# A change to a kernel

A Trainium2 kernel in Tile for eight cores. Each change is traced through the code before it is run; then its result is given, and at the end why.

## The inputs

From the reference program:

~~~python
D_MODEL = 1024
BATCH = 1
SEQ = 512
DEPTH = 2
N_MIXERS = 2
N_SUB = 3
D_FF = 2816
MLSTM_HEADS = 8
MLSTM_DQK = D_MODEL // (2 * MLSTM_HEADS)
MLSTM_DV = D_MODEL // MLSTM_HEADS
MLSTM_CHUNK = 64
CONV_WIDTH = 4
MLSTM_QK_COLS = 2 * MLSTM_HEADS * MLSTM_DQK
MLSTM_V_COLS = MLSTM_HEADS * MLSTM_DV
MLSTM_PROJ = MLSTM_QK_COLS + 2 * MLSTM_V_COLS + 2 * MLSTM_HEADS
DIL_GROUPS = ((128, 1), (512, 4), (2048, 16))
N_GROUPS = len(DIL_GROUPS)
ATTN_HEADS = 8
ATTN_HEAD_DIM = D_MODEL // ATTN_HEADS
ATTN_PROJ = N_GROUPS * 3 * ATTN_HEADS * ATTN_HEAD_DIM
ALPHA = (2 * DEPTH) ** 0.25
BETA = (8 * DEPTH) ** -0.25
LN_EPS = 1e-5
RMS_EPS = 1e-6
N_MLSTM_LAYERS = (DEPTH + 1) // 2
N_ATTN_LAYERS = DEPTH // 2
kernel_name = 'hybrid_mlstm_dilated_attn_macaron_deepnorm_adaln'
~~~

The reference program's inputs, by name, type and shape, before any split over the cores:

~~~text
x: bfloat16 [1, 512, 1024]
c: bfloat16 [1, 1024]
ada_w: bfloat16 [2, 1024, 9216]
ada_b: bfloat16 [2, 9216]
ln_g: bfloat16 [2, 3, 1024]
ln_b: bfloat16 [2, 3, 1024]
ffn_w_in: bfloat16 [2, 2, 1024, 5632]
ffn_w_out: bfloat16 [2, 2, 2816, 1024]
mlstm_w_in: bfloat16 [1, 1024, 3088]
mlstm_gate_bias: bfloat16 [1, 16]
mlstm_conv_w: bfloat16 [1, 4, 1024]
mlstm_head_gain: bfloat16 [1, 1024]
mlstm_w_out: bfloat16 [1, 1024, 1024]
attn_w_in: bfloat16 [1, 1024, 9216]
attn_w_out: bfloat16 [1, 1024, 1024]
~~~

## The kernel

This version passes the check below. Parts that the changes do not touch are left out, as marked.

~~~python
import ml_dtypes
import numpy as np
from concourse import bass, mybir
F32 = mybir.dt.float32
BF = mybir.dt.bfloat16
I32 = mybir.dt.int32
OP = mybir.AluOpType
AF = mybir.ActivationFunctionType
AX = mybir.AxisListType
ALPHA = 4.0 ** 0.25
LN_EPS = 1e-5
RMS_EPS = 1e-6
NEG = -1.0e30
# ... lines 14 to 23 left out
def _consts():
    p = np.arange(128)[:, None]
    f = np.arange(128)[None, :]
    ident = (p == f).astype(np.float32)
    utri = (p <= f).astype(np.float32)
    m0 = np.concatenate([np.where(f >= p, 0, NEG), np.where(f <= p, 0, NEG)], 1)
    ms = []
    for d in (4, 16):
# ... lines 32 to 38 stand in the diff
        self.free = dict(P=0.0, V=0.0, S=0.0, G=0.0)
        self.limits = dict(limits)
        self.parked = []
        self.tasks = []
        self.n = 0
        self.now = 0.0
    def spawn(self, gen, ready, prio):
        self.n += 1
        self._step([gen, ready, prio, self.n, None], first=True)
    def event(self):
        return {"t": None}
    def fire(self, ev, dt=0.0):
        ev["t"] = self.now + dt
    def release(self, tag):
        self.limits[tag] += 1
    def _step(self, task, first=False):
        try:
            task[4] = next(task[0]) if first else task[0].send(self.now)
# ... lines 57 to 59 left out
    def run(self):
        while self.tasks:
            best = None
            for t in self.tasks:
                req = t[4]
                if req[0] == "wait":
# ... lines 66 to 81 left out
            if req[0] == "wait":
                t[1] = max(t[1], req[1]["t"])
                self.now = t[1]
            elif req[0] == "acq":
                self.limits[req[1]] -= 1
                self.now = t[1]
            else:
# ... lines 89 to 91 left out
                self.now = en + self.HOP
                t[1] = en + (0.0 if len(req) > 2 else self.HOP)
            self._step(t)
def kernel(tc, ins, outs):
    nc = tc.nc
# ... lines 97 to 107 stand in the diff
        def psA():
            return ps.tile([128, 2, 128], F32, name="pA", tag="pA", bufs=3)
        def psB():
            return ps.tile([128, 4, 128], F32, name="pB", tag="pB", bufs=2)
        def psC():
            return ps.tile([128, 512], F32, name="pC", tag="pX", bufs=3)
        def psS():
            return ps.tile([128, 512], F32, name="pC", tag="pX", bufs=3)
        ccr = wp.tile([128, 1], BF, name="ccr")
        dma(out=ccr[:], in_=ins["c"][0, :].rearrange("(p o) -> p o", o=1), allow_slow_non_contiguous=True)
        ident = wp.tile([128, 128], BF, name="ident")
        dma2(out=ident[:], in_=c_idb[:, :])
        adat = {}
        def load_ada(k):
# ... lines 122 to 124 left out
            for h in range(n):
                w = 24 // n
                dma(out=adat[k][:, w * h:w * h + w, :],
# ... lines 128 to 131 left out
        dma(out=x_sb[:], in_=ins["x"][0].rearrange("(c q) d -> c q d", c=4)[:, bass.ds(pid * 16, 16), :])
# ... lines 133 to 136 left out
        def load_ffn(i):
# ... lines 138 to 141 left out
            for k in range(8):
                dma(out=wi[i][:, k, :, :], in_=src[:, k, :, bass.ds(pid * 352, 352)])
            w2 = ins["ffn_w_out"][l, s]
            for m in range(3):
                M = 128 if m < 2 else 96
                dma(out=wo[i][0:M, m, :], in_=w2[128 * m:128 * m + M, :])
        wm = wp.tile([128, 8, 386], BF, name="wm")
        wmo = wp.tile([128, 1024], BF, name="wmo")
        brow = wp.tile([1, 2], BF, name="brow")
# ... lines 151 to 156 stand in the diff
            src = ins["mlstm_w_in"][0].rearrange("(k p) f -> p k f", p=128)
            dma(out=grow[4:5, :], in_=ins["mlstm_head_gain"][:, :])
            dma(out=grow[0:4, 0:64], in_=ins["mlstm_conv_w"][0, :, bass.ds(pid * 64, 64)])
            dma(out=grow[0:4, 64:128], in_=ins["mlstm_conv_w"][0, :, bass.ds(pid * 64 + 512, 64)])
            dma(out=wm[:, :, 0:64], in_=src[:, :, bass.ds(pid * 64, 64)])
            dma(out=wm[:, :, 64:128], in_=src[:, :, bass.ds(pid * 64 + 512, 64)])
            for h in range(2):
                for o in range(2):
                    dma(out=wm[:, 4 * h:4 * h + 4, 128 + 128 * o:256 + 128 * o],
                        in_=src[:, 4 * h:4 * h + 4, bass.ds(pid * 128 + 1024 * (o + 1), 128)])
            for t in range(2):
                dma(out=wm[:, :, 384 + t:385 + t], in_=src[:, :, bass.ds(pid + 3072 + 8 * t, 1)], allow_slow_non_contiguous=True)
# ... lines 169 to 174 stand in the diff
            for k in range(8):
                for j in range(0, 9, 3):
                    dma(out=wa[:, k, j:j + 3, :], in_=src[:, k, j:j + 3, bass.ds(pid * 128, 128)])
            dma(out=wao[:], in_=ins["attn_w_out"][0])
            dma(out=maskf[:], in_=c_mk[:, :])
        onesl = wp.tile([128, 128], BF, name="onesl")
        onesb = wp.tile([128, 128], BF, name="onesb")
        onesf = wp.tile([128, 128], F32, name="onesf")
        zrow = wp.tile([128, 128], F32, name="zrow")
# ... lines 184 to 186 left out
        mkT = wp.tile([64, 512], BF, name="mkT")
        mvR = wp.tile([128, 4, 129], BF, name="mvR")
        gcol = wp.tile([128, 4], F32, name="gcol")
        V.memset(onesb[:], 1.0)
        V.memset(onesl[:], 1.0 / 1024.0)
        V.memset(onesf[:], 1.0)
        V.memset(zrow[:], 0.0)
        V.memset(qkp[:, 0:3], 0.0)
        V.memset(mvR[:, :, 128:129], 1.0)
        pcol = wp.tile([128, 96], F32, name="pcol")
        acol = wp.tile([128, 144], F32, name="acol")
        palpha = wp.tile([128, 96], F32, name="palpha")
# ... lines 199 to 206 left out
        rsb = [[wp.tile([128, 8, 8, 16], BF, name=f"rs{i}_{c}") for c in range(4)] for i in range(2)]
        agb = [[wp.tile([128, 8, 8, 16], BF, name=f"ag{i}_{c}") for c in range(4)] for i in range(2)]
        orecv = [agb[0][c][:].rearrange("p R g r -> p R (g r)") for c in range(4)]
        xr = [[wp.tile([128, 8, 16], F32, name=f"xr{i}_{c}") for c in range(4)] for i in range(2)]
# ... lines 211 to 217 left out
        EM = Emit(dict(pA=3, pB=2, pX=3, snd=3, post=3, ffn=2, cell=3, att=2))
        ev_h = {(k, c): EM.event() for k in range(6) for c in range(4)}
        ev_m = [EM.event() for _ in range(6)]
        ev_par = EM.event()
        ev_in = {(k, c): EM.event() for k in range(6) for c in range(4)}
        for k in (1, 4):
            ev_in[(k, -1)] = EM.event()
            ev_in[(k, -1)]["t"] = 0.0
# ... lines 226 to 231 stand in the diff
            nxt = iter(list(cc.sems))
            load_ffn(0)
            load_ada(1)
# ... lines 235 to 247 left out
            def t_start():
                yield ("S", 1.5)
                warm = wp.tile([128, 1], F32, name="warm")
                S.activation(warm[:], onesf[:, 0:1], AF.Silu)
                yield ("S", 0.2)
                S.activation(cond[:], ccr[:], AF.Silu)
                EM.spawn(t_ada(0), 5.0, -5)
# ... lines 255 to 258 left out
            def t_x():
                yield ("acq", "pX")
                yield ("P", 0.5)
                px = psC()
                for g in range(8):
                    T.matmul(px[:, 64 * g:64 * g + 64], lhsT=x_sb[:, 128 * g:128 * g + 128], rhs=ident[0:64, 0:64], start=True, stop=True)
# ... lines 265 to 269 left out
            def t_param():
# ... lines 271 to 274 left out
                for l in range(2):
                    T.matmul(pp[:, 128 + 72 * l:200 + 72 * l], lhsT=arow[:, l, :], rhs=ident[0:72, 0:72], start=True, stop=True)
                yield ("V", 0.2)
                V.tensor_copy(acol[:], pp[:, 128:272])
                EM.fire(ev_par)
                yield ("V", 0.2)
                V.tensor_copy(pcol[:], pp[:, 0:96])
                EM.release("pX")
                yield ("V", 0.2)
                V.tensor_scalar(palpha[:], pcol[:, 0:96], ALPHA, None, op0=OP.mult)
            def t_conv():
                yield ("acq", "pX")
                yield ("P", 0.3)
                pp = psC()
                T.matmul(pp[:, 0:5], lhsT=grow[:], rhs=ident[0:5, 0:5], start=True, stop=True)
# ... lines 290 to 292 left out
                EM.release("pX")
                for j in range(4):
                    yield ("V", 0.15)
                    V.tensor_scalar(cdiag[:, j, :], ident[:], ccol[:, j:j + 1], None, op0=OP.mult)
                yield ("V", 0.4)
                V.tensor_scalar(wmo[:], wmo[:], ccol[:, 4:5], 0.5, op0=OP.mult, op1=OP.mult)
            def t_ada(k):
                yield ("acq", "pX")
                yield ("P", 0.7)
                pa = psS()
                for j in range(24):
                    T.matmul(pa[:, j:j + 1], lhsT=adat[k][:, j, :], rhs=cond[:], start=True, stop=True)
                yield ("V", 0.1)
                asb = sb.tile([128, 24], F32, name="asb", tag="asb", bufs=2)
                V.tensor_copy(asb[:], pa[:, 0:24])
# ... lines 308 to 314 stand in the diff
                m = wp.tile([128, 24], F32, name=f"mod{k}")
                V.tensor_reduce(m[:], arecv[k][:].rearrange("p r f -> p f r"), axis=AX.X, op=OP.add)
                yield ("V", 0.1)
                V.tensor_tensor(m[:], m[:], acol[:, 24 * k:24 * k + 24], op=OP.add)
                yield ("V", 0.1)
                A = wp.tile([128, 8], F32, name=f"A{k}")
                V.tensor_scalar(A[:], m[:, 8:16], 1.0, None, op0=OP.add)
                gt = wp.tile([128, 8], F32, name=f"gt{k}")
                w = 1.0 if k % 3 == 1 else 0.5
                yield ("V", 0.1)
                V.tensor_scalar(gt[:], m[:, 16:24], 1.0, w, op0=OP.add, op1=OP.mult)
                B = m[:, 0:8]
                if k:
                    yield ("V", 0.1)
                    Bt = wp.tile([128, 8], F32, name=f"B{k}")
                    V.tensor_tensor(Bt[:], lnb(k - 1), A[:], op=OP.mult)
                    yield ("V", 0.1)
                    V.tensor_tensor(A[:], lng(k - 1), A[:], op=OP.mult)
                    yield ("V", 0.1)
                    V.tensor_tensor(Bt[:], Bt[:], m[:, 0:8], op=OP.add)
                    B = Bt[:]
                mods[k] = (A[:], B, gt[:])
                EM.fire(ev_m[k])
            def send_h(k, c, h):
# ... lines 339 to 345 stand in the diff
                h1 = sb.tile([128, 8, 16], F32, name="h1", tag="h1", bufs=3)
                yield ("V", 0.21)
                V.tensor_tensor(h1[:], xT[:, :, c, :], bc(A), op=OP.mult)
                h = sb.tile([128, 8, 16], BF, name="h", tag="h", bufs=3)
                yield ("V", 0.21)
                V.tensor_tensor(h[:], h1[:], bc(B), op=OP.add)
                yield ("G", 0.15)
                send_h(0, c, h)
                yield ("G", 0.3)
                G.tensor_scalar(xr[0][c][:], xT[:, :, c, :], ALPHA, 0.0, op0=OP.mult, op1=OP.add)
            def t_out(k, c, wts, acts):
                yield ("acq", "snd")
                snd = sb.tile([128, 8, 8, 16], BF, name="snd", tag="snd", bufs=3)
                done = []
                def evac(hf, pb, ev):
                    yield ("S", 0.55)
                    S.activation(snd[:, :, 4 * hf:4 * hf + 4, :].rearrange("p d g r -> p g d r"),
                                 pb[:].rearrange("p g (d r) -> p g d r", d=8), AF.Copy)
                    EM.release("pB")
                    EM.fire(ev)
                for hf in range(2):
                    yield ("acq", "pB")
                    yield ("P", 0.267 * len(acts), 0)
                    pb = psB()
                    for s4 in range(4):
                        g = 4 * hf + s4
# ... lines 372 to 385 stand in the diff
                yield ("acq", "ffn")
                hT = agb[k % 2][c]
                acts = [None] * 3
                evs = []
                def act(m, M, pa, ev):
                    yield ("S", 0.22)
                    sg = sb.tile([128, 128], F32, name="sg", tag="sg", bufs=4)
                    S.activation(sg[0:M, :], pa[0:M, 0, :], AF.Silu)
                    yield ("V", 0.22)
                    a = sb.tile([128, 128], BF, name="act", tag="act", bufs=6)
                    V.tensor_tensor(a[0:M, :], sg[0:M, :], pa[0:M, 1, :], op=OP.mult)
                    acts[m] = a[0:M, :]
                    EM.release("pA")
                    EM.fire(ev)
                for m in range(3):
                    M = 128 if m < 2 else 96
                    yield ("acq", "pA")
                    yield ("P", 1.05, 0)
                    pa = psA()
                    for t in range(2):
# ... lines 406 to 412 stand in the diff
                yield from t_out(k, c, [wo[i][0:128, 0, :], wo[i][0:128, 1, :], wo[i][0:96, 2, :]], acts)
            def t_mlstm(c):
                k = 1
                yield ("wait", ev_h[(k, c)])
# ... lines 417 to 432 stand in the diff
                    pa = psA()
                    for kk in range(8):
                        T.matmul(pa[:, 0, :], lhsT=wm[:, kk, 0:128], rhs=hT[:, :, kk, :], start=kk == 0, stop=kk == 7)
                    yield ("S", 0.2)
                    S.activation(qkp[:, 3 + 128 * c:131 + 128 * c], pa[:, 0, :], AF.Copy)
                    if c:
                        yield ("wait", ev_conv[c - 1])
                    EM.fire(ev_conv[c])
                    yield ("P", 0.27)
                    for j in range(4):
                        T.matmul(pa[:, 1, :], lhsT=cdiag[:, j, :], rhs=qkp[:, 128 * c + j:128 * c + j + 128], start=j == 0, stop=j == 3)
                    yield ("S", 0.2)
                    th = sb.tile([128, 128], F32, name="cth", tag="cth", bufs=2)
                    S.activation(th[:], pa[:, 1, :], AF.Tanh, scale=0.5)
                    yield ("V", 0.25)
                    q = sb.tile([64, 128], BF, name="mq", tag="mq", bufs=4)
                    V.scalar_tensor_tensor(q[:], th[0:64, :], 1.0, pa[0:64, 1, :], op0=OP.add, op1=OP.mult)
# ... lines 450 to 514 stand in the diff
                    Cp = mst["C"]
# ... lines 516 to 559 stand in the diff
                yield ("acq", "pB")
                yield ("P", 0.07 * (c + 1))
                pS = psB()
                for tk in range(c + 1):
# ... lines 564 to 578 stand in the diff
                pn = psA()
# ... lines 580 to 624 stand in the diff
                yield from t_out(1, c, [wmo[:]], [yy[:]])
            def t_attn(c):
                k = 4
                yield ("wait", ev_h[(k, c)])
                yield ("acq", "cell")
                hT = agb[0][c]
                hc = sb.tile([128, 8, 128], BF, name="hc", tag="hc", bufs=3)
                yield ("V", 0.4, 0)
                V.tensor_copy(hc[:].rearrange("p g (R r) -> p g R r", R=8), hT[:].rearrange("p R g r -> p g R r"))
                qs = sb.tile([128, 3, 128], BF, name="aq", tag="aq", bufs=3)
                qev = []
                def ev(g, pa, e):
                    yield ("S", 0.2)
                    S.activation(qs[:, g, :], pa[:, 0, :], AF.Copy)
                    yield ("S", 0.2)
                    S.activation(kT[:, g, 128 * c:128 * c + 128], pa[:, 1, :], AF.Copy)
                    EM.release("pA")
                    EM.fire(e)
                for g in range(3):
                    yield ("acq", "pA")
                    yield ("P", 1.05, 0)
                    pa = psA()
                    for t in range(2):
# ... lines 648 to 654 stand in the diff
                for kk in range(8):
                    T.matmul(pv[:, 0:3, :], lhsT=hc[:, kk, :], rhs=wa[:, kk, 2::3, :], start=kk == 0, stop=kk == 7)
                vev = EM.event()
                def vcopy():
                    yield ("S", 0.45)
# ... lines 660 to 666 stand in the diff
                nt = sum(ns)
                yield ("acq", "att")
# ... lines 669 to 671 left out
                mev = []
                def score(g, e):
                    yield ("wait", qev[g])
                    if c:
                        yield ("wait", ev_ak[(c - 1, g)])
                    EM.fire(ev_ak[(c, g)])
                    yield ("acq", "pX")
                    n = 128 * ns[g]
                    yield ("P", 0.066 * ns[g])
                    pS = psC()
                    T.matmul(pS[:, 0:n], lhsT=qs[:, g, :], rhs=kT[:, g, 128 * (c + 1) - n:128 * (c + 1)], start=True, stop=True)
                    yield ("V", 0.1 + 0.135 * ns[g])
                    V.tensor_tensor_reduce(out=sc[:, offs[g]:offs[g] + ns[g], :].rearrange("p a b -> p (a b)"), in0=pS[:, 0:n], in1=maskf[:, mo[g]:mo[g] + n],
                                           scale=128.0 ** -0.5, scalar=-3.0e38, op0=OP.add, op1=OP.max, accum_out=mx[:, g:g + 1])
                    EM.release("pX")
# ... lines 687 to 693 stand in the diff
                V.tensor_reduce(mx[:, 3:4], mx[:, 0:3], axis=AX.X, op=OP.max, negate=True)
                yield ("S", 0.2 + 0.095 * nt)
                P = sb.tile([128, 10, 128], BF, name="aP", tag="aP", bufs=2)
                S.activation(P[:, 0:nt, :].rearrange("p a b -> p (a b)"), sc[:, 0:nt, :].rearrange("p a b -> p (a b)"), AF.Exp, bias=mx[:, 3:4], accum_out=mx[:, 4:5])
# ... lines 698 to 701 left out
                V.tensor_scalar(dg[:], ident[:], mx[:, 5:6], None, op0=OP.mult)
                PT = sb.tile([128, 10, 128], BF, name="aPT", tag="aPT", bufs=2)
                tev = []
                def pt_copy(b0, b1, pt, e, n):
                    if n % 2 == 0:
                        yield ("V", 0.1 + 0.135 * (b1 - b0))
                        V.tensor_copy(PT[:, b0:b1, :], pt[:, 0:128 * (b1 - b0)].rearrange("p (a b) -> p a b", b=128))
                    else:
                        yield ("S", 0.2 + 0.095 * (b1 - b0))
                        S.activation(PT[:, b0:b1, :], pt[:, 0:128 * (b1 - b0)].rearrange("p (a b) -> p a b", b=128), AF.Copy)
                    EM.release("pX")
                    EM.fire(e)
                for n, b0 in enumerate(range(0, nt, 4)):
                    b1 = min(nt, b0 + 4)
                    yield ("acq", "pX")
                    yield ("P", 0.07 * (b1 - b0), 0)
                    pt = psC()
# ... lines 719 to 725 stand in the diff
                EM.fire(ev_v4[c])
                for e in tev:
                    yield ("wait", e)
                yield ("acq", "pA")
                yield ("P", 0.07 * nt)
                po = psA()
                b = 0
                for g in range(3):
                    for j in range(ns[g]):
                        T.matmul(po[:, 0, :], lhsT=vR[:, c + 1 - ns[g] + j, g, :], rhs=PT[:, b, :], start=b == 0, stop=b == nt - 1)
# ... lines 736 to 738 left out
                S.activation(oT[:], po[:, 0, :], AF.Copy)
                EM.release("pA")
                EM.release("cell")
                EM.release("att")
                yield from t_out(4, c, [wao[:]], [oT[:]])
            def t_post(k, c):
                recv = rsb[k % 2][c]
                yield ("wait", ev_m[k])
                gt = mods[k][2]
                yield ("acq", "post")
                yield ("acq", "pX")
                yield ("P", 0.54)
                st = psS()
                for R in range(8):
                    T.matmul(st[:, 0:128], lhsT=ident[:], rhs=recv[:, R, :, :], start=R == 0, stop=R == 7)
                yield ("V", 0.24)
                z = sb.tile([128, 8, 16], F32, name="z", tag="z", bufs=3)
                V.tensor_tensor(z[:], st[:, 0:128].rearrange("p (g r) -> p g r", g=8), bc(gt), op=OP.mult)
# ... lines 757 to 780 left out
                if not last:
                    yield ("wait", ev_m[k + 1])
# ... lines 783 to 793 left out
                if not last:
# ... lines 795 to 800 left out
                    yield ("G", 0.15)
                    send_h(k + 1, c, h)
                    zn = sb.tile([128, 8, 16], F32, name="zn", tag="zn", bufs=3)
                    yield ("G", 0.36)
                    G.tensor_tensor(zn[:], zc[:], bs(y), op=OP.mult)
                    yield ("G", 0.36)
                    G.tensor_tensor(zn[:], zn[:], bc(palpha[:, 8 * k:8 * k + 8]), op=OP.mult)
                    yield ("G", 0.36)
                    G.tensor_tensor(xr[(k + 1) % 2][c][:], zn[:], bc(palpha[:, 48 + 8 * k:56 + 8 * k]), op=OP.add)
                    EM.release("post")
                else:
# ... lines 812 to 815 left out
                    V.tensor_tensor(ob[:].rearrange("p r g -> p g r"), zA[:], bc(B), op=OP.add)
                    yield ("acq", "pX")
                    yield ("P", 0.1)
                    pt = psC()
                    T.matmul(pt[:, 0:128], lhsT=ob[:].rearrange("p r g -> p (r g)"), rhs=ident[:], start=True, stop=True)
                    yield ("S", 0.2)
                    fs = sb.tile([128, 128], BF, name="fs", tag="fs", bufs=2)
                    S.activation(fs[:], pt[:, 0:128], AF.Copy)
                    EM.release("pX")
                    EM.release("post")
                    yield ("G", 0.15)
                    bcast(orecv[c], fs[:], agb[0][c][:], repeat="R p f -> S p R f")
                    dst = out[0, 128 * c:128 * c + 128, :].rearrange("(R r) (g p) -> (r g) R p", R=8, g=8)
                    dma(out=dst[:, 0:4, :], in_=orecv[c][:, 0:4, :])
                    dma(out=dst[:, 4:8, :], in_=orecv[c][:, 4:8, :])
            EM.spawn(t_start(), 3.0, -8)
            EM.spawn(t_param(), 7.5, -3)
# ... lines 833 to 839 stand in the diff
            print("EVH", " ".join("%d%d:%.0f" % (k, c, (ev_h[(k,c)]["t"] or 0)) for k in range(6) for c in range(4)))
~~~

## The check

Each version is built for the chip and then run in the instruction-level simulator with its race detector on. The run must end, and the outputs must be finite and agree with the reference within bounds. A version can fail by a data race, a semaphore race, a deadlock, NaN or inf, wrong values, a read of memory that it has not written, or a refusal by the build. The simulator fills memory that was never written with NaN and refuses most reads of bytes that still belong to an earlier tile. Tile gives a tile its slot at its first write; tiles of one tag take their slots in the order in which the code first writes them, while other ready work may be reordered; a deadlock over slots is found when the kernel is built.

## Change 1, to the kernel above

~~~diff
--- before.py
+++ after.py
@@ -32,7 +32,8 @@
         full = np.where((f - p) % d == 0, 0, NEG)
         caus = np.where(((f - p) % d == 0) & (f <= p), 0, NEG)
         ms.append(np.concatenate([full, full, full, caus], 1))
-    return ident, utri, np.concatenate([m0] + ms, 1).astype(ml_dtypes.bfloat16)
+    cmask = np.where(p <= f, 0, 1.0e30).astype(np.float32)
+    return ident, utri, cmask, np.concatenate([m0] + ms, 1).astype(ml_dtypes.bfloat16)
 class Emit:
     HOP = 0.14
     def __init__(self, limits):
@@ -97,11 +98,12 @@
     V, S, G, T = nc.vector, nc.scalar, nc.gpsimd, nc.tensor
     out = outs[0]
     GRP = [list(range(8))]
-    ident_np, utri_np, mask_np = _consts()
+    ident_np, utri_np, cmask_np, mask_np = _consts()
     c_id = nc.inline_tensor(ident_np, name="c_ident")
     c_idb = nc.inline_tensor(ident_np.astype(ml_dtypes.bfloat16), name="c_identb")
     c_ut = nc.inline_tensor(utri_np, name="c_utri")
     c_mk = nc.inline_tensor(mask_np, name="c_masks")
+    c_cm = nc.inline_tensor(cmask_np, name="c_cmask")
     with tc.sbuf_pool(name="wp", bufs=1) as wp, tc.sbuf_pool(name="sb", bufs=1) as sb, tc.psum_pool(name="ps", bufs=1) as ps:
         dma = nc.sync.dma_start
         dma2 = nc.scalar.dma_start
@@ -151,6 +153,7 @@
         wa = wp.tile([128, 8, 9, 128], BF, name="wa")
         wao = wp.tile([128, 1024], BF, name="wao")
         utri = wp.tile([128, 128], F32, name="utri")
+        cmask = wp.tile([128, 128], F32, name="cmask")
         identf = wp.tile([128, 128], F32, name="identf")
         maskf = wp.tile([128, 1280], BF, name="maskf")
         def load_mlstm():
@@ -169,6 +172,7 @@
                 dma(out=brow[:, t:t + 1], in_=ins["mlstm_gate_bias"][:, bass.ds(pid + 8 * t, 1)])
             dma(out=identf[:], in_=c_id[:, :])
             dma(out=utri[:], in_=c_ut[:, :])
+            dma(out=cmask[:], in_=c_cm[:, :])
             dma(out=wmo[:], in_=ins["mlstm_w_out"][0])
         def load_attn():
             src = ins["attn_w_in"][0].rearrange("(k p) (j f) -> p k j f", p=128, f=1024)
@@ -226,6 +230,9 @@
         ev_conv, ev_k, ev_v, ev_v4 = ([EM.event() for _ in range(4)] for _ in range(4))
         ev_ak = {(c, g): EM.event() for c in range(4) for g in range(3)}
         EXCH = 2.0
+        PO = 0
+        def PR(k, c):
+            return 4 * k + c
         ENG = mybir.EngineType
         with tc.collective(replica_groups=GRP, shared_outs=shared, sems=58) as cc, \
                 tc.manual_schedule(engines={ENG.PE, ENG.Activation, ENG.DVE, ENG.Pool, ENG.SP}):
@@ -308,7 +315,7 @@
                 EM.release("pX")
                 yield ("G", 0.15)
                 bcast(arecv[k][:], asb[:], arecv[k][:], repeat="R p f -> S p R f")
-                EM.spawn(t_mod(k), EM.now + EXCH, 4 * k - 6)
+                EM.spawn(t_mod(k), EM.now + EXCH, PR(k, 0) - PO)
             def t_mod(k):
                 yield ("wait", ev_par)
                 yield ("V", 0.3)
@@ -339,7 +346,7 @@
                 dst = agb[k % 2][c]
                 bcast(dst[:].rearrange("p R g r -> p R (g r)"), h[:].rearrange("p g r -> p (g r)"), dst[:], repeat="R p f -> S p R f")
                 EM.fire(ev_h[(k, c)], EXCH)
-                EM.spawn({1: t_mlstm, 4: t_attn}.get(k, t_ffn)(*((k, c) if k not in (1, 4) else (c,))), EM.now, 4 * k + c)
+                EM.spawn({1: t_mlstm, 4: t_attn}.get(k, t_ffn)(*((k, c) if k not in (1, 4) else (c,))), EM.now, PR(k, c))
             def t_h0(c):
                 yield ("wait", ev_m[0])
                 A, B, _ = mods[0]
@@ -372,14 +379,14 @@
                         for m, (w, a) in enumerate(zip(wts, acts)):
                             T.matmul(pb[:, s4, :], lhsT=w[:, 128 * g:128 * g + 128], rhs=a, start=m == 0, stop=m == len(acts) - 1)
                     done.append(EM.event())
-                    EM.spawn(evac(hf, pb, done[-1]), EM.now, 4 * k + c)
+                    EM.spawn(evac(hf, pb, done[-1]), EM.now, PR(k, c))
                 for ev in done:
                     yield ("wait", ev)
                 yield ("G", 0.15)
                 dst = rsb[k % 2][c]
                 bcast(dst[:].rearrange("p R g r -> p R (g r)"), snd[:].rearrange("p d g r -> p d (g r)"), dst[:], rearrange="R p S f -> S p R f")
                 EM.release("snd")
-                EM.spawn(t_post(k, c), EM.now + EXCH, 4 * k + c - 6)
+                EM.spawn(t_post(k, c), EM.now + EXCH, PR(k, c) - PO)
             def t_ffn(k, c):
                 i = (k // 3) * 2 + (1 if k % 3 == 2 else 0)
                 yield ("wait", ev_h[(k, c)])
@@ -406,7 +413,7 @@
                         for kk in range(8):
                             T.matmul(pa[0:M, t, :], lhsT=wi[i][:, kk, t, 128 * m:128 * m + M], rhs=hT[:, :, kk, :], start=kk == 0, stop=kk == 7)
                     evs.append(EM.event())
-                    EM.spawn(act(m, M, pa, evs[-1]), EM.now, 4 * k + c)
+                    EM.spawn(act(m, M, pa, evs[-1]), EM.now, PR(k, c))
                 for ev in evs:
                     yield ("wait", ev)
                 EM.release("ffn")
@@ -417,16 +424,31 @@
                 yield ("acq", "cell")
                 hT = agb[1][c]
                 hc = sb.tile([128, 8, 128], BF, name="hc", tag="hc", bufs=3)
-                yield ("V", 0.4)
+                yield ("V", 0.35)
                 V.tensor_copy(hc[:].rearrange("p g (R r) -> p g R r", R=8), hT[:].rearrange("p R g r -> p g R r"))
                 yield ("acq", "pX")
-                yield ("P", 1.2, 0)
+                yield ("P", 0.25)
                 pv = psC()
                 for kk in range(8):
-                    T.matmul(pv[:, 0:258], lhsT=hc[:, kk, :], rhs=wm[:, kk, 128:386], start=kk == 0, stop=False)
+                    T.matmul(pv[:, 256:258], lhsT=hc[:, kk, :], rhs=wm[:, kk, 384:386], start=kk == 0, stop=False)
                 T.matmul(pv[:, 256:258], lhsT=onesb[0:1, :], rhs=brow[:], start=False, stop=True)
-                ev_g, ev_q, ev_so = EM.event(), EM.event(), EM.event()
+                ev_g, ev_q, ev_so, ev_i, ev_dn = EM.event(), EM.event(), EM.event(), EM.event(), EM.event()
                 R = {}
+                def vo():
+                    yield ("P", 1.05)
+                    for kk in range(8):
+                        T.matmul(pv[:, 0:256], lhsT=hc[:, kk, :], rhs=wm[:, kk, 128:384], start=kk == 0, stop=kk == 7)
+                    yield ("S", 0.2)
+                    S.activation(mvR[:, c, 0:128], pv[:, 0:128], AF.Copy)
+                    yield ("S", 0.2)
+                    so = sb.tile([128, 128], F32, name="so", tag="so", bufs=3)
+                    S.activation(so[:], pv[:, 128:256], AF.Tanh, scale=0.5)
+                    R["so"] = so
+                    EM.release("pX")
+                    if c:
+                        yield ("wait", ev_v[c - 1])
+                    EM.fire(ev_v[c])
+                    EM.fire(ev_so)
                 def qk():
                     yield ("acq", "pA")
                     yield ("P", 0.55)
@@ -450,65 +472,61 @@
                     yield ("V", 0.25)
                     V.scalar_tensor_tensor(mkT[:, 128 * c:128 * c + 128], th[64:128, :], 1.0, pa[64:128, 1, :], op0=OP.add, op1=OP.mult)
                     R["q"] = q
+                    EM.release("pA")
                     if c:
                         yield ("wait", ev_k[c - 1])
                     EM.fire(ev_k[c])
-                    EM.release("pA")
                     EM.fire(ev_q)
-                EM.spawn(qk(), EM.now, 4 * k + c)
-                def vo():
-                    yield ("S", 0.2)
-                    S.activation(mvR[:, c, 0:128], pv[:, 0:128], AF.Copy)
-                    yield ("S", 0.2)
-                    so = sb.tile([128, 128], F32, name="so", tag="so", bufs=3)
-                    S.activation(so[:], pv[:, 128:256], AF.Tanh, scale=0.5)
-                    R["so"] = so
-                    EM.release("pX")
-                    if c:
-                        yield ("wait", ev_v[c - 1])
-                    EM.fire(ev_v[c])
-                    EM.fire(ev_so)
+                gt = sb.tile([128, 2], F32, name="gates", tag="gates", bufs=4)
+                EM.spawn(qk(), EM.now, PR(k, c))
+                EM.spawn(vo(), EM.now, PR(k, c))
                 yield ("V", 0.07)
-                gt = sb.tile([128, 2], F32, name="gates", tag="gates", bufs=4)
                 V.tensor_copy(gt[:], pv[:, 256:258])
-                EM.spawn(vo(), EM.now - 0.3, 4 * k + c)
+                def irow():
+                    yield ("G", 0.26)
+                    li = sb.tile([128, 128], F32, name="li", tag="li", bufs=3)
+                    G.tensor_scalar(li[:], onesf[:], gt[:, 0:1], 0.0, op0=OP.mult, op1=OP.add)
+                    R["li"] = li
+                    EM.fire(ev_i)
                 sm = sb.tile([128, 10], F32, name="gsm", tag="gsm", bufs=4)
                 f, e, t, t2, h, lf = gt[:, 1:2], sm[:, 1:2], sm[:, 2:3], sm[:, 3:4], sm[:, 4:5], sm[:, 5:6]
                 yield ("V", 0.07)
                 V.scalar_tensor_tensor(sm[:, 0:1], f, -1.0, f, op0=OP.mult, op1=OP.min)
                 yield ("S", 0.1)
                 S.activation(e, sm[:, 0:1], AF.Exp)
+                EM.spawn(irow(), EM.now - 0.4, PR(k, c))
                 yield ("V", 0.07)
                 V.tensor_scalar(t, e, 2.0, None, op0=OP.add)
                 yield ("V", 0.07)
                 V.reciprocal(t, t)
-                yield ("V", 0.07)
-                V.tensor_tensor(t, t, e, op=OP.mult)
-                yield ("V", 0.07)
-                V.tensor_tensor(t2, t, t, op=OP.mult)
-                yield ("V", 0.07)
-                V.tensor_scalar(h, t2, 2.0 / 11.0, 2.0 / 9.0, op0=OP.mult, op1=OP.add)
+                yield ("G", 0.1)
+                G.tensor_tensor(t, t, e, op=OP.mult)
+                yield ("G", 0.1)
+                G.tensor_tensor(t2, t, t, op=OP.mult)
+                yield ("G", 0.1)
+                G.tensor_scalar(h, t2, 2.0 / 11.0, 2.0 / 9.0, op0=OP.mult, op1=OP.add)
                 for cf in (2.0 / 7.0, 2.0 / 5.0, 2.0 / 3.0, 2.0):
-                    yield ("V", 0.07)
-                    V.tensor_scalar(h, h, t2, cf, op0=OP.mult, op1=OP.add)
-                yield ("V", 0.07)
-                V.tensor_tensor(h, h, t, op=OP.mult)
+                    yield ("G", 0.1)
+                    G.tensor_scalar(h, h, t2, cf, op0=OP.mult, op1=OP.add)
+                yield ("G", 0.1)
+                G.tensor_tensor(h, h, t, op=OP.mult)
                 yield ("V", 0.07)
                 V.scalar_tensor_tensor(lf, f, 0.0, h, op0=OP.min, op1=OP.subtract)
                 yield ("V", 0.2)
-                tt = sb.tile([128, 2, 128], F32, name="tt", tag="tt", bufs=2)
-                V.tensor_scalar(tt[:, 0, :], utri[:], lf, None, op0=OP.mult)
-                yield ("V", 0.26)
-                V.scalar_tensor_tensor(tt[:, 1, :], identf[:], gt[:, 0:1], tt[:, 0, :], op0=OP.mult, op1=OP.subtract)
+                lfr = sb.tile([128, 128], F32, name="lfr", tag="lfr", bufs=3)
+                V.tensor_scalar(lfr[:], onesf[:], lf, -1.0, op0=OP.mult, op1=OP.mult)
+                yield ("wait", ev_i)
                 yield ("acq", "pX")
-                yield ("P", 0.7)
+                yield ("P", 0.9)
                 pf = psC()
-                T.matmul(pf[:, 0:256], lhsT=onesf[:], rhs=tt[:].rearrange("p a b -> p (a b)"), start=True, stop=True)
-                T.matmul(pf[:, 256:257], lhsT=utri[:], rhs=lf, start=True, stop=True)
+                T.matmul(pf[:, 0:128], lhsT=R["li"][:], rhs=identf[:], start=True, stop=False)
+                T.matmul(pf[:, 0:128], lhsT=lfr[:], rhs=utri[:], start=False, stop=True)
+                T.matmul(pf[:, 128:129], lhsT=utri[:], rhs=lf, start=True, stop=True)
+                T.matmul(pf[:, 129:130], lhsT=onesf[:], rhs=lf, start=True, stop=True)
                 yield ("wait", ev_in[(k, c - 1)])
                 Mr = sb.tile([128, 128], F32, name="Mr", tag="Mr", bufs=3)
                 Cn = wp.tile([128, 2], F32, name=f"carry{c}")
-                col = sb.tile([128, 6], F32, name="mcol", tag="mcol", bufs=4)
+                col = sb.tile([128, 8], F32, name="mcol", tag="mcol", bufs=4)
                 if c == 0:
                     Cp, Mp = zrow[:, 0:1], zrow[:, 0:1]
                 else:
@@ -516,44 +534,49 @@
                     yield ("V", 0.07)
                     V.tensor_tensor(col[:, 0:1], mst["M"], Cp, op=OP.add)
                     Mp = col[:, 0:1]
+                yield ("V", 0.07, 0)
+                V.tensor_tensor(sm[:, 6:7], gt[:, 0:1], pf[:, 128:129], op=OP.subtract)
                 yield ("V", 0.38)
-                V.tensor_tensor_scan(Mr[:], pf[:, 128:256], zrow[:], Mp, op0=OP.max, op1=OP.add)
-                yield ("V", 0.13)
-                V.scalar_tensor_tensor(sm[:, 6:7], pf[:, 256:257], Cp, gt[:, 0:1], op0=OP.add, op1=OP.subtract)
-                yield ("V", 0.08)
-                V.tensor_scalar(gcol[:, c:c + 1], sm[:, 6:7], -1.0, None, op0=OP.mult)
-                yield ("V", 0.08)
-                V.tensor_tensor(Cn[:, 0:1], pf[:, 127:128], Cp, op=OP.add)
-                yield ("V", 0.13)
-                bias = sb.tile([128, 4], F32, name="mbias", tag="mbias", bufs=4)
-                V.tensor_scalar(bias[:, 0:c + 1], gcol[:, 0:c + 1], Cp, None, op0=OP.add)
-                yield ("V", 0.08)
+                V.tensor_tensor_scan(Mr[:], pf[:, 0:128], zrow[:], Mp, op0=OP.max, op1=OP.add)
+                yield ("V", 0.08, 0)
+                V.tensor_tensor(Cn[:, 0:1], pf[:, 129:130], Cp, op=OP.add)
+                yield ("V", 0.08, 0)
                 V.tensor_tensor(Cn[:, 1:2], Mr[:, 127:128], Cp, op=OP.subtract)
                 mst["C"], mst["M"] = Cn[:, 0:1], Cn[:, 1:2]
+                yield ("V", 0.25)
+                D0 = sb.tile([128, 128], F32, name="D", tag="D", bufs=6)
+                V.scalar_tensor_tensor(D0[:], Mr[:], sm[:, 6:7], cmask[:], op0=OP.subtract, op1=OP.max)
+                if c:
+                    yield ("V", 0.07, 0)
+                    bias = sb.tile([128, 4], F32, name="mbias", tag="mbias", bufs=4)
+                    V.tensor_scalar(bias[:, 0:c], gcol[:, 0:c], Cp, None, op0=OP.add)
+                yield ("V", 0.08, 0)
+                V.tensor_tensor(gcol[:, c:c + 1], sm[:, 6:7], Cp, op=OP.subtract)
                 EM.fire(ev_in[(k, c)])
                 def guard():
-                    yield ("V", 0.25)
+                    yield ("G", 0.36)
                     dj = sb.tile([128, 128], F32, name="dj", tag="dj", bufs=2)
-                    V.tensor_tensor(dj[:], Mr[:], identf[:], op=OP.mult)
-                    yield ("V", 0.25)
-                    V.tensor_reduce(col[:, 1:2], dj[:], axis=AX.X, op=OP.add)
+                    G.tensor_tensor(dj[:], Mr[:], identf[:], op=OP.mult)
+                    yield ("S", 0.25)
+                    dk = sb.tile([128, 128], F32, name="junk", tag="junk", bufs=2)
+                    S.activation(dk[:], dj[:], AF.Copy, accum_out=col[:, 1:2])
                     yield ("V", 0.08)
-                    V.tensor_tensor(col[:, 1:2], col[:, 1:2], pf[:, 256:257], op=OP.add)
+                    V.tensor_tensor(col[:, 1:2], col[:, 1:2], pf[:, 128:129], op=OP.add)
                     EM.release("pX")
                     yield ("S", 0.1)
-                    S.activation(col[:, 2:3], col[:, 1:2], AF.Exp, scale=-1.0)
+                    S.activation(col[:, 2:3], col[:, 1:2], AF.Exp, scale=-2.0)
                     EM.fire(ev_g)
+                EM.spawn(guard(), EM.now, PR(k, c))
                 Ds = {}
                 yield ("wait", ev_q)
                 q = R["q"]
                 for tk in [c] + list(range(c)):
-                    D = sb.tile([128, 128], F32, name="D", tag="D", bufs=6)
                     if tk == c:
-                        yield ("V", 0.2)
-                        V.tensor_scalar(D[:], Mr[:], bias[:, tk:tk + 1], 0.0, op0=OP.subtract, op1=OP.max)
+                        D = D0
                         yield ("S", 0.2, 0)
                         S.activation(D[:], D[:], AF.Exp, scale=-1.0)
                     else:
+                        D = sb.tile([128, 128], F32, name="D", tag="D", bufs=6)
                         yield ("S", 0.29, 0)
                         S.activation(D[:], Mr[:], AF.Exp, scale=-1.0, bias=bias[:, tk:tk + 1])
                     Ds[tk] = D
@@ -564,15 +587,11 @@
                     T.matmul(pS[:, tk, :], lhsT=mkT[:, 128 * tk:128 * tk + 128], rhs=q[:], start=True, stop=True)
                 sDs = []
                 for tk in range(c + 1):
-                    if tk == c:
-                        yield ("V", 0.2, 0)
-                        V.tensor_tensor(Ds[tk][:], Ds[tk][:], utri[:], op=OP.mult)
                     yield ("V", 0.21, 0)
                     sD = sb.tile([128, 128], BF, name="sD", tag="sD", bufs=8)
                     V.scalar_tensor_tensor(sD[:], pS[:, tk, :], 0.125 * 0.25, Ds[tk][:], op0=OP.mult, op1=OP.mult)
                     sDs.append(sD)
                 EM.release("pB")
-                EM.spawn(guard(), EM.now, 4 * k + c)
                 yield ("wait", ev_so)
                 yield ("acq", "pA")
                 yield ("P", 0.07 * (c + 1))
@@ -580,45 +599,36 @@
                 pnf = pn[:].rearrange("p a b -> p (a b)")
                 for tk in range(c + 1):
                     T.matmul(pnf[:, 0:129], lhsT=sDs[tk][:], rhs=mvR[:, tk, :], start=tk == 0, stop=tk == c)
+                den = sb.tile([128, 6], F32, name="den", tag="den", bufs=4)
+                t1 = sb.tile([128, 128], F32, name="t1", tag="t1", bufs=3)
+                def dent1():
+                    yield ("V", 0.08, 0)
+                    V.tensor_copy(den[:, 0:1], pnf[:, 128:129])
+                    yield ("V", 0.25)
+                    V.scalar_tensor_tensor(t1[:], R["so"][:], 1.0, pnf[:, 0:128], op0=OP.add, op1=OP.mult)
+                    EM.fire(ev_dn)
+                EM.spawn(dent1(), EM.now, PR(k, c))
                 yield ("S", 0.25)
                 junk = sb.tile([128, 128], F32, name="junk", tag="junk", bufs=2)
-                S.activation(junk[:], pnf[:, 0:128], AF.Square, accum_out=col[:, 3:4])
-                yield ("V", 0.08)
-                den = sb.tile([128, 6], F32, name="den", tag="den", bufs=4)
-                V.tensor_copy(den[:, 0:1], pnf[:, 128:129])
-                yield ("V", 0.08)
-                V.scalar_tensor_tensor(den[:, 1:2], den[:, 0:1], -1.0, den[:, 0:1], op0=OP.mult, op1=OP.max)
+                S.activation(junk[:], pnf[:, 0:128], AF.Square, scale=128.0 ** -0.5, accum_out=col[:, 3:4])
+                yield ("wait", ev_dn)
+                EM.release("pA")
                 yield ("wait", ev_g)
-                yield ("V", 0.08)
-                V.tensor_tensor(den[:, 1:2], den[:, 1:2], col[:, 2:3], op=OP.max)
-                yield ("V", 0.08)
-                V.tensor_scalar(den[:, 2:3], den[:, 1:2], den[:, 1:2], RMS_EPS * 128.0, op0=OP.mult, op1=OP.mult)
-                yield ("V", 0.08)
-                V.tensor_scalar(den[:, 2:3], den[:, 2:3], col[:, 3:4], 1.0 / 128.0, op0=OP.add, op1=OP.mult)
-                yield ("wait", ev_so)
-                yield ("V", 0.25, 0)
-                t1 = sb.tile([128, 128], F32, name="t1", tag="t1", bufs=4)
-                V.scalar_tensor_tensor(t1[:], R["so"][:], 1.0, pnf[:, 0:128], op0=OP.add, op1=OP.mult)
-                EM.release("pA")
-                v, y, t = den[:, 2:3], den[:, 3:4], den[:, 4:5]
-                yield ("V", 0.08)
-                V.tensor_scalar(y.bitcast(I32), v.bitcast(I32), -0.5, float(0x5F3759DF), op0=OP.mult, op1=OP.add)
-                for _ in range(2):
-                    yield ("V", 0.08)
-                    V.tensor_scalar(t, y, y, v, op0=OP.mult, op1=OP.mult)
-                    yield ("V", 0.08)
-                    V.tensor_scalar(t, t, -0.5, 1.5, op0=OP.mult, op1=OP.add)
-                    yield ("V", 0.08)
-                    V.tensor_tensor(y, t, y, op=OP.mult)
+                yield ("G", 0.1)
+                G.tensor_scalar(den[:, 2:3], den[:, 0:1], den[:, 0:1], col[:, 2:3], op0=OP.mult, op1=OP.max)
+                yield ("G", 0.1)
+                G.tensor_scalar(den[:, 3:4], den[:, 2:3], RMS_EPS, col[:, 3:4], op0=OP.mult, op1=OP.add)
+                yield ("G", 0.25)
+                G.tensor_scalar(den[:, 4:5], den[:, 3:4], -0.5, None, op0=OP.pow)
                 yield ("V", 0.14)
-                yr = sb.tile([128, 128], BF, name="yr", tag="yr", bufs=4)
-                V.tensor_scalar(yr[:], t1[:], y, None, op0=OP.mult)
+                yr = sb.tile([128, 128], BF, name="yr", tag="yr", bufs=2)
+                V.tensor_scalar(yr[:], t1[:], den[:, 4:5], None, op0=OP.mult)
                 yield ("acq", "pA")
                 yield ("P", 0.1)
                 pt = ps.tile([128, 4, 128], BF, name="pT", tag="pA", bufs=3)
                 T.transpose(pt[:, 0, :], yr[:], ident[:])
                 yield ("S", 0.2)
-                yy = sb.tile([128, 128], BF, name="yy", tag="yy", bufs=4)
+                yy = sb.tile([128, 128], BF, name="yy", tag="yy", bufs=3)
                 S.activation(yy[:], pt[:, 0, :], AF.Copy)
                 EM.release("pA")
                 EM.release("cell")
@@ -648,7 +658,7 @@
                         for kk in range(8):
                             T.matmul(pa[:, t, :], lhsT=wa[:, kk, 3 * g + t, :], rhs=hT[:, :, kk, :], start=kk == 0, stop=kk == 7)
                     qev.append(EM.event())
-                    EM.spawn(ev(g, pa, qev[-1]), EM.now, 4 * k + c)
+                    EM.spawn(ev(g, pa, qev[-1]), EM.now, PR(k, c))
                 yield ("acq", "pB")
                 yield ("P", 1.6, 0)
                 pv = psB()
@@ -660,7 +670,7 @@
                     S.activation(vR[:, c, :, :], pv[:, 0:3, :], AF.Copy)
                     EM.release("pB")
                     EM.fire(vev)
-                EM.spawn(vcopy(), EM.now, 4 * k + c)
+                EM.spawn(vcopy(), EM.now, PR(k, c))
                 n0 = min(c, 1) + 1
                 ns = [n0, c + 1, c + 1]
                 offs = [0, n0, n0 + c + 1]
@@ -687,7 +697,7 @@
                     EM.fire(e)
                 for g in range(3):
                     mev.append(EM.event())
-                    EM.spawn(score(g, mev[-1]), EM.now, 4 * k + c)
+                    EM.spawn(score(g, mev[-1]), EM.now, PR(k, c))
                 for e in mev:
                     yield ("wait", e)
                 yield ("V", 0.08)
@@ -719,7 +729,7 @@
                     for b in range(b0, b1):
                         T.matmul(pt[:, 128 * (b - b0):128 * (b - b0) + 128], lhsT=P[:, b, :], rhs=dg[:], start=True, stop=True)
                     tev.append(EM.event())
-                    EM.spawn(pt_copy(b0, b1, pt, tev[-1], n), EM.now, 4 * k + c)
+                    EM.spawn(pt_copy(b0, b1, pt, tev[-1], n), EM.now, PR(k, c))
                 yield ("wait", vev)
                 if c:
                     yield ("wait", ev_v4[c - 1])
@@ -833,7 +843,7 @@
             EM.spawn(t_x(), 7.5, -4)
             EM.spawn(t_conv(), 24.0, 3)
             for k, r in ((1, 16.0), (2, 25.0), (3, 45.0), (4, 62.0), (5, 85.0)):
-                EM.spawn(t_ada(k), r, 4 * k - 6)
+                EM.spawn(t_ada(k), r, PR(k, 0) - PO)
             EM.run()
             mst["est"] = max(EM.free.values())
             print("EMIT estimate", EM.free)
~~~

### Trace

1. The hunks, in order.
 - `_consts`, `c_cm`, tile `cmask` [128,128] F32 and one DMA in `load_mlstm`.
 - `PO = 0`, `PR(k, c)`: the priorities of `t_mod`, `t_ada` and `t_post` lose their -6; all others keep their value.
 - `t_mlstm` head: the gates go alone into `pv[:, 256:258]`; `vo` now also does the matmuls into `pv[:, 0:256]`; the pA release in `qk` moves up.
 - Gates: `irow` on Pool writes `li`, the polynomial moves to Pool, `lfr` replaces `tt`, `pf` uses columns 0:130, `mcol` widens to 8.
 - Carry: `sm[:, 6:7]` changes meaning, `D0` is written early, `bias` only for `c > 0`, `gcol` is written last.
 - `guard` is spawned earlier, using Pool and the junk tag; the `utri` product is gone.
 - Tail: `dent1`, Pool arithmetic with `OP.pow`; t1 and yy have 3 buffers, yr has 2.
 - t_attn: only the spelling of priorities.

2. `cmask`. `return ident, utri, cmask, np.concatenate(...)` matches `ident_np, utri_np, cmask_np, mask_np`. The DMA stands in `load_mlstm` beside that of `utri`, which fills a tile used by the same cells. The tile is written whole before `V.scalar_tensor_tensor(D0[:], ...)` reads it. Nothing is unwritten here.

3. PSUM in `pv`. The gates make eight matmuls with `start=kk == 0, stop=False`, then the `brow` matmul closes the group with `stop=True`. Can the first matmul of `vo`, `start=kk == 0`, damage it? The Trainium skill's PSUM page says a starting matmul clears the written bits of the whole 2 KiB bank but leaves the data. The gates group is complete in program order before `vo` can be stepped, because `vo` is spawned after it. Its data survive, and no later matmul accumulates onto 256:258.
 The V copy of the gates and the PE writes of `vo` share a bank; Tile orders two engines on one bank of one tensor, so this costs time only.

4. Could `vo` release pX before the gates copy is emitted? The copy asks for V 0.07 at once; `vo` must first take PE 1.05 and then two S steps. A later owner would have to take that same one of three slots before the copy is emitted. The lines choosing the best task are left out, but the copy is ready at the spawn time and more than a microsecond of modelled work lies ahead of the release. Not a realistic order.

5. `pf`. With `li[k, m] = i_k`, the first matmul gives i_n in every row. With `lfr = -lf`, the second adds -F_n. So `pf[:, 0:128]` is i_n - F_n, what old columns 128:256 held (`identf` times i minus `utri` times lf, summed by ones). The two matmuls follow each other with `start=True, stop=False` and `start=False, stop=True`, and only afterwards do columns 128 and 129 start their own groups. No open group is cleared. Column 128 is F per partition, column 129 the total; the old code took the total from `pf[:, 127:128]`. The operands are all F32.

6. Who writes `R["li"]`? `irow` fires `ev_i` after the Pool write, and `yield ("wait", ev_i)` stands before the matmul. `irow` is spawned after the gates copy, so `gt` is written. Pool reads `onesf` and `gt`, both SBUF.

7. Signs over the carry. Old: `sm6 = F + Cp - i`, `gcol = -sm6`, `bias = gcol + Cp = i - F`. New: `sm6 = i - F`, `gcol = sm6 - Cp`, the same global value, and `bias` for older chunks is `gcol + Cp` as before.
 At c=0, `bias` is never made; the loop `[c] + list(range(c))` is [0], which takes `D0`. At c=1, bias column 0 exists and tk=0 uses it. At c=3, columns 0:3 serve tk 0, 1, 2. `gcol` column c is emitted before `EM.fire(ev_in[(k, c)])`, so the next chunk finds it.

8. `D0 = max(Mr - sm6, cmask)`: for p <= f it is the old clipped value; elsewhere 1e30, and exp(-1e30) is 0. The removed `utri` product did exactly this. NaN by 0 times inf? None arises: `pS` is finite and D0's exponential lies in [0, 1].

9. D slots, six. Chunk c uses c+1 of them, and at most three cells are in flight. Chunks 0, 1, 2 need 1+2+3 = 6. Chunk 3 enters only after chunk 0 released `cell`, when chunk 0's D has been read. Chunks 1 to 3 could want 9, as before the change, except that chunk 3's `D0` comes earlier. Chunk 3 must still run its hc copy, gate matmuls, polynomial and scan first, while chunk 1 needs only its score matmuls and products. An overlap of all nine is remote.

10. `guard` now runs beside the main path. It reads `Mr` and `pf[:, 128:129]`, then releases pX. The main path's reads of `pf` (sm6, scan, Cn) are all emitted before the spawn. `col[:, 1:2]` is written by `accum_out` before the V addition. `ev_g` is waited on before Pool reads `col[:, 2:3]`. The junk tag has two writers of the same shape, each calling `tile()` just before its write and nobody reading: no order is upset.

11. Denominator. Old: v = (den² · eps · 128 + sum of squares)/128, with den = max(|n|, exp(-m)). New: `den0*den0` max exp(-2m), times eps, plus a mean square, because `scale=128.0 ** -0.5` is squared. The same v; pow(-0.5) replaces the bit trick and Newton steps. Can exp(-2m) overflow? It needs m below about -44; m is at least the position's own input gate, since the scan takes its maximum. The gate values are not printed, but such gates would be extraordinary.

12. Is Pool legal? `sm`, `den`, `col`, `dj`, `li` are SBUF; `den[:, 0:1]` is brought out of PSUM by V in `dent1`. The skill's rule that GpSimd cannot touch PSUM is kept. Whether `OP.pow` is taken on Pool the Trainium skill does not say; this stays a small open risk. On V, each instruction has at most one PSUM tensor: `gt` with pf, `so` with pnf, `col` with pf.

13. `dent1` and pA. Square is emitted on S, then `wait ev_dn`, then `EM.release("pA")`; both V reads of `pnf` precede the fire. `R["so"]` exists because `wait ev_so` preceded. t1 and den are made before the spawn and written inside it. With three cells, chunk 3's t1 takes the slot of chunk 0, whose reader `yr` was emitted before `EM.release("cell")`.

14. yr with two buffers: chunk 2's yr needs chunk 0's transpose. A deadlock would need chunks 0 and 1 both stuck between yr and pA while chunk 2 passes; the carry chain staggers the chunks and the lower ones have the better priority number. yy with three: chunk 3 needs chunk 0's `t_out` matmuls emitted, and chunk 3 is far behind. Neither closes by construction, but both look safe in time.

15. Space. `tt` frees 2048 bytes, t1 512, yr 512, yy 256; li and lfr add 1536 each, cmask 512, mcol 32. Growth is about 288 bytes; the total cannot be formed.

16. Priorities and exchanges. The calls are as many as before: 6 + 24 + 24 + 4 = 58, the sems given. Buffer reuse rests on data: every core's send into `rsb` or `agb` two steps later depends on results of every core's earlier reads, through the h and partial-sum exchanges. The lost -6 moves no such edge. `t_ada` still takes and returns pX without other waits while holding it.

17. Weighing. No certain fault appears. The riskiest new access is the Pool and V use of PSUM results around the early pA release; `yield ("wait", ev_dn)` before `EM.release("pA")` closes it. What remains is `OP.pow` on Pool, the tight yr slots, and the unknown total of SBUF. The forecast is that the version passes.

Verdict before the run: it passes the check (chance of passing: 80 in 100).

### Result

The version was refused by the build.

~~~text
AssertionError: tensor_scalar on nc.gpsimd: op0=pow and op1=bypass must each be one of bypass, add, subtract, mult, max, min, is_equal, is_gt, is_ge, is_le, is_lt, the Pool engine's TENSOR_SCALAR op set (neuron-cc: NCC_IXCG966 "Instruction engine check failed (Pool)"; a bit-vector op pair is a Vector-engine-only form there, NCC_IBIR766). not_equal and the bit-vector ops run on nc.vector.tensor_scalar; divide, pow, mod and abs_max on neither engine's tensor_scalar
~~~

## Trying a fix

Steps 12 and 17 of the trace left this open: `OP.pow` on Pool. The message names `op0=pow`; its `op1=bypass` comes from the scalar `None` without an `op1` in `G.tensor_scalar(den[:, 4:5], den[:, 3:4], -0.5, None, op0=OP.pow)`. It bars pow from Vector's tensor_scalar too, so the repair must supply v to the power -0.5 by allowed operations.

~~~diff
--- before.py
+++ after.py
@@ -619,6 +619,14 @@
                 yield ("G", 0.1)
                 G.tensor_scalar(den[:, 3:4], den[:, 2:3], RMS_EPS, col[:, 3:4], op0=OP.mult, op1=OP.add)
-                yield ("G", 0.25)
-                G.tensor_scalar(den[:, 4:5], den[:, 3:4], -0.5, None, op0=OP.pow)
+                v, y, t = den[:, 3:4], den[:, 4:5], den[:, 5:6]
+                yield ("V", 0.08)
+                V.tensor_scalar(y.bitcast(I32), v.bitcast(I32), -0.5, float(0x5F3759DF), op0=OP.mult, op1=OP.add)
+                for _ in range(2):
+                    yield ("G", 0.1)
+                    G.tensor_scalar(t, y, y, v, op0=OP.mult, op1=OP.mult)
+                    yield ("G", 0.1)
+                    G.tensor_scalar(t, t, -0.5, 1.5, op0=OP.mult, op1=OP.add)
+                    yield ("G", 0.1)
+                    G.tensor_tensor(y, t, y, op=OP.mult)
                 yield ("V", 0.14)
                 yr = sb.tile([128, 128], BF, name="yr", tag="yr", bufs=2)
~~~

The seed is the old kernel's Vector instruction on the same v, and two Newton rounds follow on Pool with only mult and add. `den` has six columns, so column 5 holds t and no space is added. The other printed Pool tensor_scalar calls use mult, add or max. The build stopped early, so a slot deadlock around the two yr buffers, the SBUF total or a race may still show; the longer tail shifts the emitted order a little. Chance of passing: 77 in 100.

The patched version passed the check.

The run confirms that the check passes once the power is gone; the patched version was not run on a chip. The patch cures the fault for the check, because the refused operation no longer exists. It gives up part of the change: the seed is again a Vector instruction, with two Newton rounds on Pool in place of one instruction. The slots of yr and the SBUF total, named as risks in the forecast, showed no fault.

## Why change 1 failed

The deciding rule comes from the build's own assertion: an engine's tensor_scalar takes a fixed set of operations, and shapes, memory and order of events play no part in it. Before the change the tail of `t_mlstm` was protected because it took the reciprocal root on V by the `0x5F3759DF` bit trick and two Newton rounds, which use only mult and add.

On a chip. The build refuses this version, so no program exists and nothing reaches a chip.

The trace in hindsight. Step 12 judged the risk wrongly when it called `OP.pow` on Pool "a small open risk", and step 17 then wrote "No certain fault appears", which was false, and ranked the pA release as the riskiest access. Nothing supported "small". The change puts an operation that the printed lines of the earlier kernel never use on an engine to which the arithmetic had just been moved. All other Pool tensor_scalar calls printed use mult, add or max. That contrast showed where the risk lay.

Step 14 left the yr and yy slots open; the patched version keeps the same buffer counts and passed, so they are no fault by the check. Step 15's growth recounts correctly before any padding of tiles: 3616 added, 3328 freed, 288 bytes.

To carry over. When a change brings in an ALU operation that the kernel has not used on that engine and instruction form, check the pair of instruction and operation on its own; for `tensor_scalar`, pow is refused on Pool and, by the message, on Vector too.
